# A change to a kernel

A Trainium2 kernel in raw Bass. Each change is traced through the code before it is run; then its result is given, and at the end why.

## The inputs

From the reference program:

~~~python
D_MODEL = 1024
BATCH = 1
SEQ = 512
DEPTH = 2
DEC_BATCH = 8
DEC_SEQ = 8
PAST_LEN = 2048
PAGE_SIZE = 128
N_MIXERS = 2
N_ATTN_LAYERS = (DEPTH + 1) // 2
N_GLA_LAYERS = DEPTH // 2
EPS = 1e-6
WINDOW = 128
HEAD_DIM = 64
N_HEADS = D_MODEL // HEAD_DIM
N_KV_HEADS = 4
GROUP = N_HEADS // N_KV_HEADS
Q_DIM = N_HEADS * HEAD_DIM
KV_DIM = N_KV_HEADS * HEAD_DIM
GLA_HEADS = 4
GLA_DK = D_MODEL // 2
GLA_DV = D_MODEL
GLA_DK_HEAD = GLA_DK // GLA_HEADS
GLA_DV_HEAD = GLA_DV // GLA_HEADS
GLA_GATE_RANK = 16
GLA_GATE_NORMALIZER = 16.0
GLA_CHUNK = 64
GLA_IN_DIM = 2 * GLA_DK + 2 * GLA_DV + GLA_GATE_RANK
D_FF = -(-(8 * D_MODEL) // (3 * 256)) * 256
kernel_name = 'swa_gla_hybrid_decode_step'
_drawn_inputs = setup_inputs
def setup_inputs(seed: int = 0) -> dict:
    key = jax.random.key(seed)
    ks = jax.random.split(key, 18)
    f32 = jnp.float32
    nrm = lambda k, shape, scale: jax.random.normal(k, shape, f32) * scale
    return {
        'x_prompt': nrm(ks[0], (BATCH, SEQ, D_MODEL), 1.0),
        'x_sample': nrm(ks[1], (DEC_BATCH, DEC_SEQ, D_MODEL), 1.0),
        'cache_k': nrm(ks[2], (N_ATTN_LAYERS, DEC_BATCH, WINDOW, N_KV_HEADS, HEAD_DIM), 1.0),
        'cache_v': nrm(ks[3], (N_ATTN_LAYERS, DEC_BATCH, WINDOW, N_KV_HEADS, HEAD_DIM), 1.0),
        'state_gla': nrm(ks[4], (N_GLA_LAYERS, DEC_BATCH, GLA_HEADS, GLA_DK_HEAD, GLA_DV_HEAD), 1.0),
        'norm_mix': 1.0 + nrm(ks[5], (DEPTH, D_MODEL), 0.05),
        'norm_ffn': 1.0 + nrm(ks[6], (DEPTH, D_MODEL), 0.05),
        'norm_final': 1.0 + nrm(ks[7], (D_MODEL,), 0.05),
        'w_attn_in': nrm(ks[8], (N_ATTN_LAYERS, D_MODEL, Q_DIM + 2 * KV_DIM), D_MODEL ** -0.5),
        'w_attn_out': nrm(ks[9], (N_ATTN_LAYERS, Q_DIM, D_MODEL), Q_DIM ** -0.5),
        'attn_sinks': nrm(ks[10], (N_ATTN_LAYERS, N_HEADS), 0.5),
        'w_gla_in': nrm(ks[11], (N_GLA_LAYERS, D_MODEL, GLA_IN_DIM), D_MODEL ** -0.5),
        'w_gla_gate_up': nrm(ks[12], (N_GLA_LAYERS, GLA_GATE_RANK, GLA_DK), GLA_GATE_RANK ** -0.5),
        'b_gla_gate': nrm(ks[13], (N_GLA_LAYERS, GLA_DK), 0.1),
        'gla_out_norm': 1.0 + nrm(ks[14], (N_GLA_LAYERS, GLA_DV_HEAD), 0.05),
        'w_gla_out': nrm(ks[15], (N_GLA_LAYERS, GLA_DV, D_MODEL), GLA_DV ** -0.5),
        'w_ffn_in': nrm(ks[16], (DEPTH, D_MODEL, 2 * D_FF), D_MODEL ** -0.5),
        'w_ffn_out': nrm(ks[17], (DEPTH, D_FF, D_MODEL), D_FF ** -0.5),
    }
def setup_inputs(seed=0):
    import zlib
    import numpy as np
    out = dict(_drawn_inputs(seed))
    spreads = {}
    factors = {}
    for name, (base, spread) in spreads.items():
        noise = np.random.default_rng([zlib.crc32(name.encode()), seed]).standard_normal(out[name].shape)
        drawn = base * np.exp(spread * noise) if base else spread * noise
        out[name] = __import__('jax').numpy.asarray(drawn.astype(out[name].dtype))
    for name, factor in factors.items():
        out[name] = (out[name] * factor).astype(out[name].dtype)
    return out
~~~

## The kernel

This version passes the check below. Parts that the changes do not touch are left out, as marked.

~~~python
from contextlib import ExitStack
import numpy as np
import concourse.bass as bass
from concourse import mybir
F32 = mybir.dt.float32
FR = mybir.dt.float32r
BF16 = mybir.dt.bfloat16
U8 = mybir.dt.uint8
WIDTH = {F32: 4, FR: 4, BF16: 2, U8: 1}
ALU = mybir.AluOpType
ACT = mybir.ActivationFunctionType
P = 128
D = 1024
KC = D // P
NP_TOK = 512
NB, NT = 8, 8
NS_TOK = NB * NT
N = NP_TOK + NS_TOK
H = N // 2
# ... lines 20 to 23 left out
NKV, GRP = 4, 4
# ... lines 25 to 38 left out
NBLK = 189
# ... lines 40 to 42 left out
VG_BANK = (4, 5, 6, 7, 3)
HI_PARTS = [(3, EARLY, True), (O_HALF, B_F2[0] + 24, False),
            (B_F2[0] + 24, B_F1[1] + 2, True), (B_F1[1] + 2, NBLK - 1, False)]
LATER = O_HALF - EARLY
STAGE = 4
PIECE = 256
WARM = 5
RING = 2
# ... lines 51 to 59 left out
        for ph, (f0, f1) in enumerate(PHASES):
# ... lines 61 to 69 left out
ORDER, IN_AT, DOWN_AT = block_order()
# ... lines 71 to 79 left out
COUNT = {n: i + 1 for i, n in enumerate(WHOLE)}
NOT_OWN = [n for n0, n1, own in HI_PARTS if not own for n in range(n0, n1) if n in COUNT] + [NBLK - 1]
# ... lines 82 to 106 left out
        self.sem = sem
# ... lines 108 to 116 left out
class Chain:
    def __init__(self, eng, sem):
        self.eng, self.sem, self.n = eng, sem, 0
    def link(self, ins):
        self.n += 1
        ins.then_inc(self.sem, 1)
        self.eng.wait_ge(self.sem, self.n)
# ... lines 124 to 127 left out
STEPS = attention_steps()
# ... lines 129 to 131 left out
ENDING = [d for d, step in enumerate(STEPS) if step[0] == "s" or step[2] == 1]
O_HALF_A, O_ALL = ENDING.index(STEPS.index(("s", 1))) + 1, len(ENDING)
def o_use(d):
    return min(j for j, last in enumerate(ENDING) if last >= d)
def attention_fills():
# ... lines 137 to 139 left out
    for (kind, m), (early, late) in room.items():
        parts = [(early, i) for i in ((0, 0, 2, 2) if early < 0 else (0, 0, 1, 2))]
        parts += [(late, i) for i in (0, 0, 1, 2)]
        for c, at in enumerate(parts):
# ... lines 144 to 147 left out
    for at, unit in zip(parts, units):
        out.setdefault(at, []).append(unit)
    return out
FILLS = attention_fills()
Q_DONE = {unit[1]: at for (at, _), units in FILLS.items() for unit in units if unit[0] == "q" and unit[2] == KC - 1}
O_DONE = {unit[1]: at for at, units in FILLS.items() for unit in units if unit[0] == "o" and unit[2] == 1}
# ... lines 154 to 160 stand in the diff
    for h in range(GH):
        out += head_blocks(h)
    return out
def head_blocks(h):
# ... lines 165 to 195 left out
def raw(ap):
    return ap.bitcast(F32)
def build(nc, io):
    with ExitStack() as es:
        def sem(name):
            return es.enter_context(nc.semaphore(name))
        arena = es.enter_context(nc.sbuf_tensor("arena", [P, 212800], U8))
        here = [16512]
        def at(name, off, shape, dt=F32):
            return nc.alloc_sbuf_tensor_at(name, shape, dt, offset=off)
# ... lines 206 to 215 left out
        wst = sb("wst", [P, STAGE, 1024])
        x_at.append(here[0])
        whi = sb("whi", [P, RING, 1024], FR)
        x_at.append(here[0])
        wlo = sb("wlo", [P, RING, 1024], FR)
        acc = sb("acc", [P, N])
        rbc = sb("rbc", [P, N])
# ... lines 223 to 225 left out
        mean1 = sb("mean1", [P, P])
        gains = sb("gains", [P, 5, KC])
        rcol = sb("rcol", [P, 8])
        scol = sb("scol", [P, 8])
        epsz = sb("epsz", [P, 2])
        epsc, zero = epsz[:, 0:1], epsz[:, 1:2]
# ... lines 232 to 245 left out
        hhi = at("hhi", hhi_at, [P, FC, N], FR)
        hlo = at("hlo", hlo_at, [P, FC, N], FR)
        tail = take(12480)
        assert here[0] <= 229312, here[0]
# ... lines 250 to 256 stand in the diff
        bhi = at("bhi", r1 + 18432, [P, 3, 4, H], FR)
        thi = at("thi", r2, [P, 4, 4, H], FR)
        t32 = at("t32", r2 + 18432, [P, 3, 4, H])
        tlo = at("tlo", r2 + 18432, [P, 3, 4, H], FR)
# ... lines 261 to 272 left out
        htraw = {i: at(f"h{i}raw", ht_at[j][1], q4) for i, j in (("T1", "T2"), ("T2", "T4"), ("T3", "T3"), ("T4", "T4"))}
        more_hi = at("more_hi", hlo_at + 9216, [P, 3, 512], FR)
        more_at = (hlo_at + 15360, tail + 8064, tail + 10112)
        more_lo = [at(f"more_lo{i}", off, [P, 512], FR) for i, off in enumerate(more_at)]
        more_sum = [at(f"more_sum{i}", off, [P, 512]) for i, off in enumerate(more_at[:2])]
        ring_sum = at("ring_sum", x_at[2], [P, RING, 1024])
# ... lines 279 to 283 left out
        bias = at("bias", r2, [P, 16, 256])
# ... lines 285 to 303 left out
        S = at("S", r2 + 11776, [P, NCH, DV])
# ... lines 305 to 320 left out
        ps = es.enter_context(nc.psum_tensor("ps", [P, 8, 512], F32))
# ... lines 322 to 330 left out
        arrived = [sem(f"weights_arrived{i}") for i in range(STAGE)]
        zeroed = sem("zero_written")
        hi_split = sem("weights_hi_split")
        act_split = sem("weights_hi_split_by_scalar")
# ... lines 335 to 337 left out
        x_new, sq_done, hi_done = sem("x_updated"), sem("squares_done"), sem("x_hi_done")
# ... lines 339 to 358 left out
        h_hi, h_lo = [sem("h_hi0"), sem("h_hi1")], [sem("h_lo0"), sem("h_lo1")]
        b_hi, b_lo = sem("hidden_B11_hi"), sem("hidden_B11_lo")
        d_add = [sem("down_added0"), sem("down_added1")]
        y_done, s_y = sem("y_done"), sem("y_stored")
# ... lines 363 to 369 stand in the diff
        pt_done, pt_read, pv_done = sem("probs_turned"), sem("probs_turned_copied"), sem("pv_done")
        o_hi, o_lo = sem("attn_o_hi"), sem("attn_o_lo")
        unit_done, unit_read = sem("out_unit_done"), sem("out_unit_read")
        even_done = sem("out_even_tile_done")
        silr_done, gates_ready = sem("silu_r_done"), sem("gates_ready")
        sums_spread, samples_spread = sem("sample_squares_spread"), sem("samples_spread")
        s_s0in, s_s0out, s_sp = sem("sample_states_loaded"), sem("sample_states_stored"), sem("prompt_state_stored")
        gp = Tally(sem("gla_tensor"), gla_tensor_events())
        gv = Tally(sem("gla_vector"), gla_vector_events())
# ... lines 379 to 385 stand in the diff
            if n == B_O1 + 2:
                return o1hi[:, :], o1lo[:, :]
            return whi[:, n % RING, :], wlo[:, n % RING, :]
        def used(n):
            return w_used, COUNT[n]
        def added(l, ph, m):
            return (x_new if ph == 2 else d_add[l]), x_updates(l, ph, m)
        def quarter(q, l):
            if q in ("S1", "S2", "A22"):
                i = ("S1", "S2", "A22").index(q)
                return more_hi[:, i, :], more_lo[i][:, :], more_sum[i][:, :] if i < 2 else None
            r = (B_F1[l] + (q in ("S3", "S4"))) % RING
            c = slice(512, 1024) if q in ("A12", "S4") else slice(0, 512)
            return whi[:, r, c], wlo[:, r, c], ring_sum[:, r, c]
# ... lines 400 to 410 left out
        def ring_free(eng, n):
            for l in range(2):
                for ph, u in zip(DOWN_OF, LAST):
                    if n in DOWN_AT[l][ph][0:2]:
                        return eng.wait_ge(product_done[7 if n == DOWN_AT[l][ph][1] else 2], ordinal(l, u))
            eng.wait_ge(*used(n - RING))
# ... lines 417 to 445 left out
        def _(sp):
            w = io["w_blocks"]
            def piece(i):
                c = slice(PIECE * i, PIECE * (i + 1))
                sp.dma_start(wst[:, 0, c], w[0][:, c]).then_inc(s_w0[i] if i < 3 else arrived[0], 16)
            def chunk(c):
                sp.dma_start(x[:, c, :], io["x"][:, c, :]).then_inc(s_x[c], 16)
# ... lines 453 to 459 left out
            sp.dma_start(wst[:, 1, :], w[1]).then_inc(arrived[1], 16)
            chunk(6)
            sp.dma_start(wst[:, 2, :], w[2]).then_inc(arrived[2], 16)
# ... lines 463 to 465 left out
            for name, t in consts:
                sp.dma_start(t[tuple(slice(None) for _ in t.shape)], io[name]).then_inc(s_const, 16)
            sp.dma_start(wst[:, 3, :], w[3]).then_inc(arrived[3], 16)
            sp.dma_start(bias[:, :, :], io["bias"]).then_inc(s_bias, 16)
            for n, (dst, name) in ((STAGE, (ktx[:, :, :, 0:WIN], "ktx")), (STAGE + 1, (Vc[:, :, :], "vc"))):
                sp.wait_ge(*split_of(n - STAGE))
                sp.dma_start(wst[:, n % STAGE, :], w[n]).then_inc(arrived[n % STAGE], 16)
                sp.dma_start(dst, io[name]).then_inc(s_ctx, 16)
            for b in range(4):
                r = slice(32 * b, 32 * b + 32)
                r0 = 64 * (b % 2)
                sp.dma_start(bm[r, :, :], io["bm"][r0:r0 + 32, b // 2::2, :]).then_inc(s_rows, 16)
                for gg in range(2):
                    h = slice(2 * gg, 2 * gg + 2)
                    sp.dma_start(sbias[r, h, :], io["sbias"][32 * gg:32 * gg + 32]).then_inc(s_rows, 16)
                    sp.dma_start(sinks[r, h], io["sinks"][32 * gg:32 * gg + 32]).then_inc(s_rows, 16)
            for n in range(STAGE + 2, O_HALF + STAGE):
                sp.wait_ge(*split_of(n - STAGE))
                if n < B_O0:
                    sp.dma_start(wst[:, n % STAGE, :], w[n]).then_inc(arrived[n % STAGE], 16)
                else:
                    m, c0 = B_O0 + (2 * n - 2 * B_O0) % KC, 512 * (n // O_HALF)
                    sp.dma_start(wst[:, n % STAGE, :].rearrange("p (t c) -> p t c", t=2),
                                 w[m:m + 2, :, c0:c0 + 512].rearrange("t p c -> p t c")
                                 ).then_inc(arrived[n % STAGE], 16)
            def stage_free(n):
                if n in COUNT:
                    sp.wait_ge(*split_of(n))
# ... lines 494 to 496 left out
                sp.wait_ge(summed["S3"], ordinal(l, u))
                if by_transfer(q, u):
                    sp.wait_ge(q_neg[q], transfers(q, l, u))
                else:
                    sp.wait_ge(*low_of(q, l, u))
# ... lines 502 to 513 stand in the diff
            def split(n):
                slot, own = n % STAGE, n in OWN
                if own:
                    pool.wait_ge(arrived[slot], 16 * (n // STAGE + 1))
                    pool.wait_ge(*used(B_O1 - 1 if n == B_O1 + 2 else n - RING))
                    nc.gpsimd.tensor_tensor(ring(n)[0], wst[:, slot, :], zero[:, :].broadcast_to([P, 1024]),
                                            ALU.add).then_inc(hi_split, 1)
                    pool.wait_ge(hi_split, OWN.index(n) + 1)
                else:
                    pool.wait_ge(act_split, NOT_OWN.index(n) + 1)
                hi, lo = ring(n)
                nc.gpsimd.tensor_tensor(lo, wst[:, slot, :], raw(hi), ALU.subtract).then_inc(w_split, 1)
            def quarter_low(q, l, u):
                hi, lo, _ = quarter(q, l)
                n = blocks_of(l, u)[q == "A22"]
                c = slice(0, 512) if q == "A11" else slice(512, 1024)
                if by_transfer(q, u):
                    pool.wait_ge(q_neg[q], transfers(q, l, u))
                    pool.dma_start(lo, io["w_blocks"][ORDER[n]][:, c], accum_op=ALU.add).then_inc(q_moved[q], 16)
                else:
                    pool.wait_ge(q_hi[q], ordinal(l, u))
                    nc.gpsimd.tensor_tensor(lo, wst[:, n % STAGE, c], raw(hi), ALU.subtract).then_inc(q_lo[q], 1)
            def ffn(l):
                for n in range(B_F1[l], IN_AT[l][N_DIRECT]):
                    split(n)
                for ph, us in zip(DOWN_OF, SERIES):
                    quarter_low("A11", l, us[0])
                    quarter_low("A12", l, us[0])
                    for u, nxt in zip(us, us[1:]):
                        quarter_low("A11", l, nxt)
# ... lines 544 to 550 stand in the diff
            for n in list(range(3, EARLY)) + list(range(O_HALF, B_F1[0])):
                split(n)
            ffn(0)
# ... lines 554 to 559 stand in the diff
            def three(out, stat, mov, start, stop, skip=False):
                mm(out, stat[0], mov[0], start=start, stop=False, skip_group_check=skip)
                mm(out, stat[0], mov[1], start=False, stop=False, skip_group_check=skip)
                return mm(out, stat[1], mov[0], start=False, stop=stop, skip_group_check=skip)
            def feature_block(b, n, src, c0, nch, first, last, fresh=None, part=None):
                lo, hi = part or (0, nch)
                w_hi, w_lo = ring(n)
                for c in range(lo, hi):
# ... lines 568 to 570 left out
                    for a in range(2):
                        s = slice(a * H, (a + 1) * H)
                        ins = three(ps[:, b + a, 0:H], (w_hi[:, w], w_lo[:, w]),
                                    (src[0][:, c0 + c, s], src[1][:, c0 + c, s]),
# ... lines 575 to 577 left out
            def tile(n, b, src, before=None):
# ... lines 579 to 581 left out
                feature_block(b, n, src, 0, KC, True, True).then_inc(w_used, 1)
# ... lines 583 to 662 left out
            def scores(d):
                if STEPS[d][0] == "p":
                    _, n, j = STEPS[d]
# ... lines 666 to 705 left out
            def values(d):
# ... lines 707 to 711 left out
                if STEPS[d][0] == "p":
                    _, n, j = STEPS[d]
# ... lines 714 to 798 left out
            def ffn(l):
# ... lines 800 to 856 left out
                def down(ph, m, c0, c1):
                    f0, f1 = PHASES[ph]
                    n = DOWN_AT[l][ph][m]
                    if c0 == 0:
                        pe.wait_ge(*split_of(n))
                        if m >= 2:
                            pe.wait_ge(*added(l, ph, m - 2))
# ... lines 864 to 867 left out
                    for c in range(c0, c1):
# ... lines 869 to 871 left out
                        for a in range(2):
                            s = slice(a * H, (a + 1) * H)
                            hi, lo = hidden_tile(f0 + c)
                            ins = three(ps[:, 2 * (m % 2) + a, 0:H], (whi[:, n % RING, w], wlo[:, n % RING, w]),
# ... lines 876 to 878 left out
                for ph, us in zip(DOWN_OF, SERIES):
# ... lines 880 to 883 left out
                    n_in = PHASES[ph][1] - PHASES[ph][0]
                    down(ph, 0, 0, 2)
                    left_up(before)
                    down(ph, 0, 2, n_in)
                    for m in range(1, KC - 2 if l and ph else KC):
                        down(ph, m, 0, n_in)
# ... lines 890 to 902 stand in the diff
                for i, src in enumerate((gs, sq)):
                    pe.wait_ge(sq_last, 2 * a + i + 1)
                    ins = token_sums(a, src, (False, True)[i])
                ins.then_inc(tok_sums, 1)
# ... lines 907 to 913 stand in the diff
                            pe.wait_ge(*split_of(n))
                            pe.wait_ge(*added(1, 2, m - 2))
# ... lines 916 to 933 stand in the diff
                if h == 0:
                    pe.wait_ge(gates_ready, 1)
                else:
                    pe.wait_ge(gv.sem, gv["v", h - 2] if h > 1 else gv["z", 0])
                b = 4 if h else 1
                for a in range(2):
                    ins = mm(ps[:, b + a, 0:H], wz[0:96, h, :], gds[0:96, a * H:(a + 1) * H], start=True, stop=True)
# ... lines 941 to 949 left out
            def scores_and_keys(h):
# ... lines 951 to 955 left out
                for t in range(NQB):
                    ts = slice(t * P, (t + 1) * P)
                    ins = mm(ps[:, 6, ts], k1[:, ts], q1[:, ts], start=True, stop=True)
                ins.then_inc(gp.sem, gp.one("at", h))
                mm(packed(ps[:, 7, 0:P]), k1s[:, :], q1[:, NP_TOK:N], start=True, stop=True).then_inc(gp.sem, gp.one("ats", h))
# ... lines 961 to 1075 left out
        def _(dve):
            chain = Chain(dve, v_chain)
            tt, ts, stt = nc.vector.tensor_tensor, nc.vector.tensor_scalar, nc.vector.scalar_tensor_tensor
# ... lines 1079 to 1115 left out
            def read_values(part, last_block, dst, c0, width, two=False):
                dve.wait_ge(*used(last_block))
                for t in range(TT):
                    m = P if part else min(P, N - t * P)
                    src = ps[0:m, 3 + t // 2, t % 2 * width:(t % 2 + 1) * width] if two else ps[0:m, VG_BANK[t], 0:width]
# ... lines 1121 to 1180 left out
            def biased(d):
# ... lines 1182 to 1185 left out
                if STEPS[d][0] == "p":
                    _, n, j = STEPS[d]
# ... lines 1188 to 1234 left out
            def sample_views(t, bank):
                gg, bh = divmod(t, 2)
                src = ps[:, bank, 0:P].rearrange("p (b j k) -> p j b k", b=4, j=GRP)
# ... lines 1238 to 1285 left out
            def ffn(l):
# ... lines 1287 to 1291 left out
                def up(f):
                    dve.wait_ge(*used(IN_AT[l][f] + 1))
                    dve.wait_ge(silu_done[l], TILES.index(f) + 1)
                    chain.link(tt(gs[:, :], gs[:, :], rbc[:, :], ALU.mult))
                    tt(halves(h32), pair(2), halves(gs), ALU.mult).then_inc(u_read[l], 1)
                def hidden_low(f):
                    dve.wait_ge(h_hi[l], whole_tiles(f))
                    hi, lo = hidden_tile(f)
                    tt(lo, flat_of(f), raw(hi), ALU.subtract).then_inc(h_lo[l], 1)
                def half_low(f):
                    j = f % 4
                    dve.wait_ge(b_hi, turn_of(l, f))
                    tt(h1lo[:, j, :], h32[:, 0:H], raw(h1hi[:, j, :]), ALU.subtract).then_inc(b_lo, 1)
                def hidden_sum(op, f):
# ... lines 1306 to 1319 left out
                    tt(out, a, b, ALU.subtract).then_inc(ht_sum[op], 1)
                def sum_of_hidden_low(op, f):
# ... lines 1322 to 1325 left out
                    tt(htlo[op][:, j, :], htraw[op][:, j, :], raw(hthi[op][:, j, :]), ALU.subtract).then_inc(ht_lo[op], 1)
# ... lines 1327 to 1338 left out
                def token_sum(op, a, b):
                    _, _, out = operand(op)
                    tt(out, a, b, ALU.subtract).then_inc(t_summed, 1)
                def operand_low(op):
                    hi, lo, flat = operand(op)
                    dve.wait_ge(op_hi, 7 * l + HIGHS.index(op) + 1)
                    tt(lo, flat, raw(hi), ALU.subtract).then_inc(op_lo[op], 1)
# ... lines 1346 to 1356 left out
                def sum_s1(u):
                    n = blocks_of(l, u)[1]
                    dve.wait_ge(arrived[n % STAGE], 16 * (n // STAGE + 1))
                    weight_sum("S1", u, stage(u, "21"), stage(u, "22"), ALU.add)
                def sum_s2(u):
                    n = blocks_of(l, u)[0]
                    dve.wait_ge(arrived[n % STAGE], 16 * (n // STAGE + 1))
# ... lines 1364 to 1368 left out
                def last_a22_low(u):
                    hi, lo, _ = quarter("A22", l)
                    dve.wait_ge(q_hi["A22"], ordinal(l, u))
                    tt(lo, stage(u, "22"), raw(hi), ALU.subtract).then_inc(q_lo["A22"], 1)
                def sum_low(q, u):
# ... lines 1374 to 1378 left out
                    tt(lo, flat, raw(hi), ALU.subtract).then_inc(q_lo[q], 1)
                def bank_of(u):
                    return 4 + ordinal(l, u) % 2
                def left_hidden(u):
# ... lines 1383 to 1385 left out
                    dve.wait_ge(silu_done[l], TILES.index(f) + 1)
                    tt(h32[:, 0:H], ps[:, bank_of(u), 0:H], gs[:, 0:H], ALU.mult).then_inc(seven_read, 1)
                def left_x(u):
                    dve.wait_ge(product_done[4], ordinal(l, u))
                    xm = x[:, 2 * u[2] + 1, 0:H]
                    tt(xm, ps[:, bank_of(u), 0:H], xm, ALU.add).then_inc(seven_read, 1)
                def top(u):
                    o = ordinal(l, u)
                    if u[0] == "in":
# ... lines 1395 to 1400 left out
                        tt(gs[:, 0:H], ps[:, 6, 0:H], kept[:, 0, :], ALU.add).then_inc(top_read, 1)
                        dve.wait_ge(product_done[3], o)
                        dve.wait_ge(copied[6], o)
                        tt(gs[:, H:N], ps[:, 7, 0:H], kept[:, 2, :], ALU.add).then_inc(top_read, 1)
# ... lines 1405 to 1412 left out
                    tt(xl, ps[:, 6, 0:H], xl, ALU.add).then_inc(top_read, 1)
                    dve.wait_ge(product_done[3], o)
                    tt(xr, ps[:, 7, 0:H], xr, ALU.add).then_inc(top_read, 1)
                def corner(u):
                    o = ordinal(l, u)
                    dve.wait_ge(copied[5], o)
                    if u[0] == "in":
# ... lines 1420 to 1422 left out
                        tt(h32[:, H:N], ps[:, bank_of(u), 0:H], kept[:, 1, :], ALU.add).then_inc(corner_read, 1)
                        return
                    xr = x[:, 2 * u[2] + 1, H:N]
                    chain.link(tt(xr, xr, kept[:, 1, :], ALU.add))
                    dve.wait_ge(product_done[7], o)
                    tt(xr, ps[:, bank_of(u), 0:H], xr, ALU.add).then_inc(corner_read, 1)
                def right_hidden(u):
                    f = u[1]
                    dve.wait_ge(silu_done[l], TILES.index(f) + 1)
                    dve.wait_ge(corner_read, ordinal(l, u))
                    out = htraw["T3"][:, f % 4, :] if in_halves(u) and first_half(f) else h32[:, H:N]
                    ins = tt(out, h32[:, H:N], gs[:, H:N], ALU.mult)
# ... lines 1435 to 1437 left out
                        hidden_sum("T2", f)
                        hidden_sum("T3", f)
                def down(ph, m):
                    dve.wait_ge(*used(DOWN_AT[l][ph][m]))
# ... lines 1442 to 1447 stand in the diff
                gate(0)
                normed_x(0, 4)
                up(0)
                normed_x(4, KC)
# ... lines 1452 to 1568 left out
            tt(gd[0:RANK, :].rearrange("p (a n) -> p a n", a=2), ps[0:RANK, 0:2, 0:H],
               rbc[0:RANK, :].rearrange("p (a n) -> p a n", a=2),
               ALU.mult).then_inc(tile_read.sem, tile_read.one("gate", 0))
# ... lines 1572 to 1575 left out
            tt(gds[32:32 + RANK, :], gd[0:RANK, :], raw(gds[0:RANK, :]), ALU.subtract).then_inc(gates_ready, 1)
# ... lines 1577 to 1614 left out
            def products(h):
                dve.wait_ge(tile_read.sem, tile_read["k", h])
                dve.wait_ge(ga.sem, ga["e1", h])
                tt(q1[:, :], q1[:, :], QK[:, 2 * h, :], ALU.mult).then_inc(gv.sem, gv.one("q1", h))
# ... lines 1619 to 1622 left out
            def carried(h):
                dve.wait_ge(ga.sem, ga["e3", h])
                tt(q2[:, :], q2[:, :], QK[:, 2 * h, :], ALU.mult).then_inc(gv.sem, gv.one("q2", h))
# ... lines 1626 to 1658 left out
                dve.wait_ge(gp.sem, gp["at", h])
# ... lines 1660 to 1745 left out
            for m in range(KC):
                dve.wait_ge(*used(B_O1 + m))
                add_projection(3, m)
                if m == 2:
# ... lines 1750 to 1787 stand in the diff
        def _(act):
            chain = Chain(act, a_chain)
            fn = nc.scalar.activation
            def chunk(t, m):
                return t[:, m, :] if isinstance(m, int) else t[:, bass.ds(m, 1), :]
            def gain(k, m):
                return gains[:, k, m:m + 1] if isinstance(m, int) else gains[:, k, bass.ds(m, 1)]
            def prepare(k, m, first=False):
                if k:
                    act.wait_ge(x_new, m + (KC * (k - 1) + 1))
                if k < 4:
                    fn(chunk(xhi, m), chunk(x, m), ACT.Copy, scale=gain(k, m)).then_inc(hi_done, 1)
                if k or not first:
                    act.wait_ge(acc_done, m + KC * k)
                fn(sq[:, :] if isinstance(m, int) else sq[:, :].unsqueeze(1), chunk(x, m),
                   ACT.Square).then_inc(sq_done, 1)
            def rms(k, b, columns):
                act.wait_ge(norm_mm, k + 1)
                ins = fn(halves(std), pair(b), ACT.Sqrt, bias=epsc[:, :])
                if columns:
                    fn(scol[:, 0:NQB], ps[:, 2, 0:2 * NQB].rearrange("p (t e) -> p t e", e=2)[:, :, 0], ACT.Sqrt,
                       bias=epsc[:, :])
                    m = P if k == 2 else NS_TOK
                    ins = fn(scol[0:m, NQB:TT], ps[0:m, 2, 2 * NQB:2 * NQB + 1], ACT.Sqrt, bias=epsc[0:m, :])
                ins.then_inc(std_done, 1)
            def early(n):
                act.wait_ge(arrived[n % STAGE], 16 * (n // STAGE + 1))
                act.wait_ge(w_used, n - (RING - 1))
                fn(whi[:, n % RING, :], wst[:, n % STAGE, :], ACT.Copy).then_inc(early_hi, 1)
            act.dma_start(gains[:, :, :], io["gains"]).then_inc(s_gain, 16)
            for c in range(1, KC, 2):
                act.dma_start(x[:, c, :], io["x"][:, c, :]).then_inc(s_x[c], 16)
            act.wait_ge(zeroed, 1)
            fn(scol[:, 7:8], zero[:, :], ACT.Copy)
            def high(m):
                act.wait_ge(s_x[m], 16)
                fn(xhi[:, m, :], x[:, m, :], ACT.Copy, scale=gains[:, 0, m:m + 1]).then_inc(hi_done, 1)
            def squares(m):
                if m:
                    act.wait_ge(acc_done, m)
                fn(sq[:, :], x[:, m, :], ACT.Square).then_inc(sq_done, 1)
            for m in range(4):
                act.wait_ge(s_w0[m] if m < 3 else arrived[0], 16)
                c = slice(PIECE * m, PIECE * (m + 1))
                fn(whi[:, 0, c], wst[:, 0, c], ACT.Copy).then_inc(first_hi, 1)
# ... lines 1833 to 1838 left out
            fn(whi[:, 1, :], wst[:, 1, :], ACT.Copy).then_inc(first_hi, 1)
            for m in range(4, KC):
                high(m)
                squares(m - 1)
                if m == KC - 2:
                    act.wait_ge(arrived[2], 16)
                    act.wait_ge(w_used, 1)
                    fn(whi[:, 0, :], wst[:, 2, :], ACT.Copy).then_inc(first_hi, 1)
# ... lines 1847 to 1850 left out
            fn(bias[:, :, :], bias[:, :, :], ACT.Copy, scale=-1.0).then_inc(bias_turned, 1)
            act.dma_start(io["k_kept"], io["k_cache"][:, NT:WIN, :]).then_inc(s_out, 16)
            act.dma_start(io["v_kept"], io["v_cache"][:, NT:WIN, :]).then_inc(s_out, 16)
# ... lines 1854 to 1856 left out
            fn(sbias[:, :, :], sbias[:, :, :], ACT.Copy, scale=-1.0).then_inc(bias_turned, 1)
            act.wait_ge(tile_read.sem, tile_read["K", 1])
            act.dma_start(io["k_new"], KT[:, :, NP_TOK - WIN:N]).then_inc(s_out, 16)
            act.dma_start(io["v_new"][0:P, :], V[:, NQB - 1, :]).then_inc(s_out, 16)
            act.dma_start(io["v_new"][P:P + NS_TOK, :], V[0:NS_TOK, NQB, :]).then_inc(s_out, 16)
# ... lines 1862 to 1883 left out
            def o_high(d):
# ... lines 1885 to 1887 left out
                if STEPS[d][0] == "p":
                    n = STEPS[d][1]
                    fn(hhi[:, n, 0:NP_TOK], ps[:, bank, :], ACT.Copy).then_inc(o_hi, 1)
                else:
                    gg, bh = divmod(STEPS[d][1], 2)
                    src = ps[:, bank, 0:P].rearrange("p (b j k) -> p j b k", b=4, j=GRP)
                    tok = slice(NP_TOK + 32 * bh, NP_TOK + 32 * bh + 32)
                    fn(hhi[:, GRP * gg:GRP * (gg + 1), tok].rearrange("p j (b k) -> p j b k", b=4), src,
                       ACT.Copy).then_inc(o_hi, 1)
            def late_split(n):
                act.wait_ge(arrived[n % STAGE], 16 * (n // STAGE + 1))
                ring_free(act, n)
                fn(whi[:, n % RING, :], wst[:, n % STAGE, :], ACT.Copy).then_inc(act_split, 1)
# ... lines 1901 to 1921 left out
            def ffn(l):
# ... lines 1923 to 1943 left out
                def operand_high(op):
                    hi, _, flat = operand(op)
# ... lines 1946 to 2048 left out
            for dst, name in ((q1[:, 0:NQB * P], "cm"), (q2[:, :], "scanm")):
                act.dma_start(dst, io[name]).then_inc(s_glac, 16)
            for j in range(4):
                r, q = slice(32 * j, 32 * j + SPREAD), slice(SPREAD * j, SPREAD * j + SPREAD)
                act.dma_start(k1[r, 0:NS_TOK], io["cms"][q, :]).then_inc(s_glac, 16)
                act.dma_start(k1[r, NS_TOK:NS_TOK + 2], io["km1"][q, 2 * j:2 * j + 2]).then_inc(s_glac, 16)
            rms(2, 0, True)
            def log_term(h):
# ... lines 2057 to 2059 left out
                fn(t2[:, :], t2[:, :], ACT.Exp, scale=-1.0).then_inc(ga.sem, ga.one("exp", h))
                act.wait_ge(ga.sem, ga["exp", h])
                fn(t2[:, :], t2[:, :], ACT.Ln, bias=1.0).then_inc(ga.sem, ga.one("ln", h))
            def decays(h):
# ... lines 2064 to 2067 left out
                fn(q1[:, :], t1[:, :], ACT.Exp, scale=g).then_inc(ga.sem, ga.one("e1", h))
                fn(k1[:, :], t1[:, :], ACT.Exp, scale=-g).then_inc(ga.sem, ga.one("e2", h))
                act.wait_ge(gv.sem, gv["d2", h])
                fn(k2[:, :], t2[:, :], ACT.Exp, scale=g).then_inc(ga.sem, ga.one("ek", h))
# ... lines 2072 to 2074 left out
            def decay_in(h):
# ... lines 2076 to 2078 left out
                fn(q2[:, :], bb[:, h % 2, :], ACT.Exp, scale=1.0 / 16.0).then_inc(ga.sem, ga.one("e3", h))
# ... lines 2080 to 2083 left out
            act.dma_start(S0[:, :, :], io["s0"][0]).then_inc(s_s0in, 16)
            def output_hi(h):
                for d, y in enumerate((t1, t2)):
                    act.wait_ge(gv.sem, gv[f"yt{d}", h])
                    fn(hhi[:, 2 * h + d, :], y[:, :], ACT.Copy).then_inc(ga.sem, ga.one(f"hi{d}", h))
            def turned_keys(h):
# ... lines 2090 to 2094 left out
                fn(ke[:, NQB, :], ps[:, 5, 0:P], ACT.Copy).then_inc(ga.sem, ga.one("ke", h))
# ... lines 2096 to 2108 left out
            for h in range(GH):
                ahead = head_blocks(h)
                nxt = h + 1 < GH
                for j in range(4):
# ... lines 2113 to 2117 left out
                    if j == 0:
                        if h:
                            act.wait_ge(gv.sem, gv["v", h - 1])
                            act.dma_start(io["s_sample"][h - 1], S0[:, :, :]).then_inc(s_s0out, 16)
# ... lines 2122 to 2124 left out
                    if j == 1:
                        if h:
                            act.wait_ge(s_s0out, 16 * h)
                            act.dma_start(S0[:, :, :], io["s0"][h]).then_inc(s_s0in, 16)
                        turned_keys(h)
                    if j == 2:
# ... lines 2131 to 2133 left out
                        act.dma_start(io["s_prompt"][h], S[:, NCH - 1, :]).then_inc(s_sp, 16)
# ... lines 2135 to 2137 left out
            for m in range(KC):
                prepare(3, m, m == 0)
            act.wait_ge(gv.sem, gv["v", GH - 1])
            act.dma_start(io["s_sample"][GH - 1], S0[:, :, :]).then_inc(s_s0out, 16)
# ... lines 2142 to 2152 stand in the diff
    t["epsc"] = np.full((P, 1), EPS, f)
    t["mean1"] = np.full((P, P), 1.0 / D, f)
    t["ident"] = np.eye(P, dtype=f)
    dist = np.arange(P)[:, None] + WIN - np.arange(2 * WIN)[None]
    ok = (dist >= 0) & (dist <= WIN)
    heads = [8 * (n // 4) + 4 * hd + n % 4 for n in range(8) for hd in range(2)]
    t["bias"] = np.stack([np.where(ok, -SLOPES[h] * dist.astype(f), f(NEG)).astype(f) for h in heads], 1)
# ... lines 2160 to 2166 left out
    t["km1"] = (np.arange(NS_TOK)[:, None] // NT == np.arange(NB)[None]).astype(f)
    s, q = np.arange(P)[:, None], np.arange(P)[None]
    t["cm"] = np.tile(((s // CH == q // CH) & (s <= q)).astype(f), (1, 4))
    s, q = np.arange(NS_TOK)[:, None], np.arange(NS_TOK)[None]
# ... lines 2171 to 2179 left out
def weight_blocks(w_attn_in, w_attn_out, w_gla_in, w_gla_out, w_ffn_in, w_ffn_out):
    out = []
    def add(a):
# ... lines 2183 to 2213 left out
def kernel(x_prompt, x_sample, cache_k, cache_v, state_gla, norm_mix, norm_ffn, norm_final,
# ... lines 2215 to 2240 left out
    io = {k: nc.dram_tensor(k + "_in", v.shape, mybir.dt.from_np(v.dtype), kind="ExternalInput").ap()
# ... lines 2242 to 2245 left out
    for k, shape in outs.items():
        io[k] = nc.dram_tensor(k + "_out", shape, F32, kind="ExternalOutput").ap()
# ... lines 2248 to 2260 left out
~~~

## The check

Each version is built for the chip and then run in the instruction-level simulator with its race detector on. The run must end, and the outputs must be finite and agree with the reference within bounds. A version can fail by a data race, a semaphore race, a deadlock, NaN or inf, wrong values, a read of memory that it has not written, or a refusal by the build. The simulator fills memory that was never written with NaN and refuses most reads of bytes that still belong to an earlier tile.

## Change 1, to the kernel above

~~~diff
--- before.py
+++ after.py
@@ -154,7 +154,9 @@
 SPLIT_AT = {6 + i: 2 * i - 1 for i in range(10)}
 O_BANK = (4, 2, 0)
 LATE_SPLIT_AT = {16: ND - 1, 17: ND}
-COLS = [(c * P, min(P, H - c * P)) for c in range(-(-H // P))]
+TOKENS = (slice(0, 3 * P), slice(3 * P, N))
+COLS = ([(c * P, P) for c in range(3)], [(0, P), (P, NS_TOK)])
+BY_POOL = (0, 1, 2)
 LAST_TILES = (KC - 2, KC - 1)
 def tiles_in_order():
     out = [("K", 0), ("K", 1)] + [("Q", n) for n in range(8)] + [("gate", 0), ("q", 0), ("k", 0)]
@@ -250,7 +252,7 @@
         gs = at("gs", tail, [P, N])
         h32 = at("h32", tail + 2304, [P, N])
         kept = at("kept", tail + 4608, [P, 3, H])
-        diags = [at("diag0", tail + 2304, [P, len(COLS), P]), at("diag1", tail + 4608, [P, len(COLS), P])]
+        diags = [at("diag0", tail + 2304, [P, 3, P]), at("diag1", tail + 4608, [P, 3, P])]
         r1, r2 = hhi_at + KC * N * 4, hlo_at + KC * N * 4
         xn = at("xn", r1, [P, KC, N])
         xnl = at("xnl", r1, [P, KC, N], FR)
@@ -363,7 +365,9 @@
         last_half = sem("last_tile_half_done")
         last_read, sq_last = sem("last_tile_read"), sem("last_squares_done")
         tok_sums, tok_std, diag_done = sem("token_sums_done"), sem("token_rms_done"), sem("diagonal_done")
-        rb_done = sem("inv_rms_spread")
+        rb_done, rb_copied = sem("inv_rms_spread"), sem("inv_rms_copied")
+        x_gained, y_pool = sem("last_x_gained"), sem("y_by_gpsimd")
+        late_lows = sem("last_blocks_lo")
         v_chain, a_chain = sem("vector_chain"), sem("scalar_chain")
         s_ktx = sem("new_keys_placed")
         sc_done, sm_done, ex_done, pr_done = sem("scores_done"), sem("scores_biased"), sem("exp_done"), sem("probs_done")
@@ -379,7 +383,11 @@
         ga = Tally(sem("gla_scalar"), gla_scalar_events())
         v_read = Tally(sem("v_tiles_read"), [(part, t) for part in range(3) for t in range(TT)])
         block = es.enter_context(nc.Block())
+        def by_vector(n):
+            return n >= DOWN_AT[1][2][2]
         def split_of(n):
+            if by_vector(n):
+                return late_lows, n - DOWN_AT[1][2][2] + 1
             return ((w_split, n + 1) if n < EARLY else (early_split, n + 1 - EARLY) if n < O_HALF
                     else (w_split, COUNT[n] - LATER))
         def ring(n):
@@ -502,12 +510,9 @@
             for n in range(O_HALF + STAGE, NBLK):
                 stage_free(n - STAGE)
                 sp.dma_start(wst[:, n % STAGE, :], w[ORDER[n]]).then_inc(arrived[n % STAGE], 16)
-            for m in range(KC):
-                sp.wait_ge(y_done, m + 1)
-                sp.dma_start(io["y"][:, m, 0:H], x[:, m, 0:H]).then_inc(s_y, 16)
-            for m in range(KC):
-                sp.wait_ge(y_done, KC + m + 1)
-                sp.dma_start(io["y"][:, m, H:N], x[:, m, H:N]).then_inc(s_y, 16)
+            for i, (a, m) in enumerate([(0, m) for m in range(3, KC)] + [(1, m) for m in range(KC)]):
+                sp.wait_ge(y_done, i + 1)
+                sp.dma_start(io["y"][:, m, TOKENS[a]], x[:, m, TOKENS[a]]).then_inc(s_y, 16)
             sp.wait_ge(s_y, 16 * 2 * KC)
         @block.gpsimd
         def _(pool):
@@ -544,7 +549,8 @@
                         quarter_low("A22", l, u)
                         quarter_low("A12", l, nxt)
                     for n in DOWN_AT[l][ph]:
-                        split(n)
+                        if not by_vector(n):
+                            split(n)
             nc.gpsimd.memset(zero[:, :], 0.0).then_inc(zeroed, 1)
             pool.wait_ge(zeroed, 1)
             pool.wait_ge(w_split, 3)
@@ -554,6 +560,11 @@
             for n in range(B_VG, B_F1[1]):
                 split(n)
             ffn(1)
+            pool.wait_ge(rb_copied, 1)
+            for i, m in enumerate(BY_POOL):
+                pool.wait_ge(x_gained, i + 1)
+                nc.gpsimd.tensor_tensor(x[:, m, TOKENS[0]], x[:, m, TOKENS[0]], rbc[:, TOKENS[0]], ALU.mult
+                                        ).then_inc(y_pool, 1)
         @block.tensor
         def _(pe):
             mm = nc.tensor.matmul
@@ -890,13 +901,14 @@
                 if l:
                     last_down()
             def token_sums(a, src, last):
-                for c, (t0, m) in enumerate(COLS):
-                    ins = mm(ps[0:m, 4 + a, 2 * c:2 * c + 2], src[:, a * H + t0:a * H + t0 + m], mean1[:, 0:2],
+                for c, (t0, m) in enumerate(COLS[a]):
+                    t0 += TOKENS[a].start
+                    ins = mm(ps[0:m, 4 + a, 2 * c:2 * c + 2], src[:, t0:t0 + m], mean1[:, 0:2],
                              start=last is None and c == 0, stop=last is True, skip_group_check=True)
                 return ins
             def spread(a, bank):
                 pe.wait_ge(diag_done, a + 1)
-                for c, (t0, m) in enumerate(COLS):
+                for c, (t0, m) in enumerate(COLS[a]):
                     ins = mm(ps[:, bank, t0:t0 + m], mean1[0:m, :], diags[a][0:m, c, 0:m], start=True, stop=True)
                 ins.then_inc(rb_done, 1)
             def last_sums(a):
@@ -907,7 +919,7 @@
             def last_down():
                 f0, f1 = PHASES[2]
                 for a in range(2):
-                    s = slice(a * H, (a + 1) * H)
+                    s, n_tok = TOKENS[a], TOKENS[a].stop - TOKENS[a].start
                     for i, m in enumerate(LAST_TILES):
                         n = DOWN_AT[1][2][m]
                         if a == 0:
@@ -916,18 +928,19 @@
                         for c in range(f1 - f0):
                             hi, lo = hidden_tile(f0 + c)
                             w = slice(c * P, (c + 1) * P)
-                            ins = three(ps[:, 2 * i + a, 0:H], (whi[:, n % RING, w], wlo[:, n % RING, w]),
+                            ins = three(ps[:, 2 * i + a, 0:n_tok], (whi[:, n % RING, w], wlo[:, n % RING, w]),
                                         (hi[:, s], lo[:, s]), c == 0, c == f1 - f0 - 1)
-                            if a == 1 and i == 0 and c == 3:
-                                last_sums(0)
-                            if a == 1 and i == 1 and c == 4:
-                                spread(0, 6)
                         ins.then_inc(last_half, 1)
+                        if a == 1 and i == 0:
+                            last_sums(0)
                     if a == 0:
                         pe.wait_ge(acc_done, KC * 5 - 2)
                         for half in range(2):
                             token_sums(half, acc, None)
+                spread(0, 6)
                 last_sums(1)
+                pe.wait_ge(last_read, 2)
+                spread(0, 2)
                 spread(1, 7)
             ffn(0)
             def gate_pre(h):
@@ -1442,6 +1455,11 @@
                     if ph:
                         dve.wait_ge(seven_read, ordinal(l, LAST[1]))
                     tt(cols(x, m), pair(2 * (m % 2)), cols(x, m), ALU.add).then_inc(added(l, ph, m)[0], 1)
+                    if l and ph:
+                        n = DOWN_AT[1][2][m + 2]
+                        dve.wait_ge(act_split, NOT_OWN.index(n) + 1)
+                        tt(wlo[:, n % RING, :], wst[:, n % STAGE, :], raw(whi[:, n % RING, :]), ALU.subtract
+                           ).then_inc(late_lows, 1)
                     if ph:
                         prepare(k + 1, m, m == 0)
                 first, second = UNITS[0:2]
@@ -1750,38 +1768,40 @@
                     sequence_states(GH - 1)
             ffn(1)
             def last_tile(a, i):
-                s, m, o = slice(a * H, (a + 1) * H), LAST_TILES[i], 2 * a + i + 1
+                s, m, o = TOKENS[a], LAST_TILES[i], 2 * a + i + 1
                 dve.wait_ge(last_half, o)
-                tt(x[:, m, s], ps[:, 2 * i + a, 0:H], x[:, m, s], ALU.add).then_inc(last_read, 1)
+                tt(x[:, m, s], ps[:, 2 * i + a, 0:s.stop - s.start], x[:, m, s], ALU.add).then_inc(last_read, 1)
                 dve.wait_ge(last_read, o)
                 tt((gs, sq)[i][:, s], x[:, m, s], x[:, m, s], ALU.mult).then_inc(sq_last, 1)
             def diagonal(a):
                 dve.wait_ge(tok_std, a + 1)
                 col = 4 * a
-                nc.vector.reciprocal(rcol[:, col:col + 2], scol[:, col:col + 2])
-                chain.link(nc.vector.reciprocal(rcol[0:COLS[2][1], col + 2:col + 3],
-                                                scol[0:COLS[2][1], col + 2:col + 3]))
-                for c, (_, m) in enumerate(COLS):
+                if a == 0:
+                    chain.link(nc.vector.reciprocal(rcol[:, 0:3], scol[:, 0:3]))
+                else:
+                    nc.vector.reciprocal(rcol[:, 4:5], scol[:, 4:5])
+                    chain.link(nc.vector.reciprocal(rcol[0:NS_TOK, 5:6], scol[0:NS_TOK, 5:6]))
+                for c, (_, m) in enumerate(COLS[a]):
                     ins = ts(diags[a][0:m, c, 0:m], ident[0:m, 0:m], rcol[0:m, col + c:col + c + 1], float(D),
                              ALU.mult, ALU.mult)
                 ins.then_inc(diag_done, 1)
             def scaled(a, m):
-                s = slice(a * H, (a + 1) * H)
-                stt(x[:, m, s], x[:, m, s], gains[:, 4, m:m + 1], ps[:, 6 + a, 0:H], ALU.mult, ALU.mult
+                s = TOKENS[a]
+                stt(x[:, m, s], x[:, m, s], gains[:, 4, m:m + 1], ps[:, 6 + a, 0:s.stop - s.start], ALU.mult, ALU.mult
                     ).then_inc(y_done, 1)
             dve.wait_ge(acc_done, KC * 5 - 2)
             last_tile(0, 0)
             last_tile(0, 1)
             last_tile(1, 0)
             diagonal(0)
+            last_tile(1, 1)
             dve.wait_ge(rb_done, 1)
-            last_tile(1, 1)
-            for m in range(3):
+            scaled(0, 3)
+            scaled(0, 4)
+            diagonal(1)
+            for m in range(5, KC):
                 scaled(0, m)
-            diagonal(1)
-            for m in range(3, KC):
-                scaled(0, m)
-            dve.wait_ge(rb_done, 2)
+            dve.wait_ge(rb_done, 3)
             for m in range(KC):
                 scaled(1, m)
         @block.scalar
@@ -2142,11 +2162,19 @@
             act.wait_ge(s_s0out, 16 * GH)
             act.wait_ge(s_sp, 16 * GH)
             ffn(1)
-            for a in range(2):
-                act.wait_ge(tok_sums, a + 1)
-                fn(scol[:, 4 * a:4 * a + 2], ps[:, 4 + a, 0:4:2], ACT.Sqrt, bias=epsc[:, :])
-                fn(scol[0:COLS[2][1], 4 * a + 2:4 * a + 3], ps[0:COLS[2][1], 4 + a, 4:5], ACT.Sqrt,
-                   bias=epsc[0:COLS[2][1], :]).then_inc(tok_std, 1)
+            act.wait_ge(sq_done, KC * 4 + len(BY_POOL))
+            for m in BY_POOL:
+                fn(x[:, m, TOKENS[0]], x[:, m, TOKENS[0]], ACT.Copy, scale=gains[:, 4, m:m + 1]).then_inc(x_gained, 1)
+            act.wait_ge(tok_sums, 1)
+            fn(scol[:, 0:3], ps[:, 4, 0:6:2], ACT.Sqrt, bias=epsc[:, :]).then_inc(tok_std, 1)
+            act.wait_ge(tok_sums, 2)
+            fn(scol[:, 4:5], ps[:, 5, 0:1], ACT.Sqrt, bias=epsc[:, :])
+            fn(scol[0:NS_TOK, 5:6], ps[0:NS_TOK, 5, 2:3], ACT.Sqrt, bias=epsc[0:NS_TOK, :]).then_inc(tok_std, 1)
+            act.wait_ge(rb_done, 2)
+            fn(rbc[:, TOKENS[0]], ps[:, 2, TOKENS[0]], ACT.Copy).then_inc(rb_copied, 1)
+            for i, m in enumerate(BY_POOL):
+                act.wait_ge(y_pool, i + 1)
+                act.dma_start(io["y"][:, m, TOKENS[0]], x[:, m, TOKENS[0]]).then_inc(s_y, 16)
 def tables():
     f = np.float32
     t = {}
~~~

### Trace

1. Hunks in order.
 - Constants: `COLS` becomes two lists over `TOKENS` (0:384, 384:576); `BY_POOL = (0, 1, 2)`.
 - `diags`: middle dimension 3, at tail+2304 and tail+4608.
 - New semaphores `rb_copied`, `x_gained`, `y_pool`, `late_lows`.
 - `by_vector` and `split_of`: the blocks from `DOWN_AT[1][2][2]` on are counted by `late_lows`.
 - SP: y stores become 5 + 8, by `y_done`.
 - Pool: skips those splits; at the end multiplies x[0..2] by `rbc`.
 - PE: `token_sums`, `spread`, `last_down` use the new token ranges; a new spread into bank 2, and the in-loop sums move.
 - DVE `down`: new low split after each add in the last phase.
 - DVE tail: the new widths, `diagonal`, `scaled` order, `rb_done` 3.
 - ACT: gains x[0..2], takes roots, copies bank 2 to `rbc`, stores three y pieces.

2. Shapes. N = 576, H = 288. The old `COLS` was (0,128),(128,128),(256,32), length 3, so diag sizes are unchanged at 3*128*4 = 1536 bytes per partition; tail+2304..3840 and tail+4608..6144. `COLS[1]` = (0,128),(128,64): 192 tokens, equal to 576-384. `n_tok` 384 and 192 both fit a 512-column bank.

3. Banks of `last_down`. `2*i+a` gives a=0: banks 0, 2; a=1: banks 1, 3. Before these, `down(ph, m, ...)` for m = 0..5 uses banks `2*(m%2)+a`: m=4 in banks 0 and 1, m=5 in 2 and 3. The new first write to bank 0 is guarded by `pe.wait_ge(*added(1, 2, m - 2))` inside the printed `if a == 0`, m=6 waiting on the add of 4 and m=7 on 5. These adds read both banks of each pair through `pair(2 * (m % 2))`, so banks 1 and 3 are free as well. Closed.

4. Is a same-bank read met in the tail? `last_tile(a,i)` reads bank 2i+a after `last_half` >= 2a+i+1; PE increments in order (0,0),(0,1),(1,0),(1,1). Those values match. `spread(0, 2)` writes bank 2, whose last reader is `last_tile(0,1)`, o = 2; `pe.wait_ge(last_read, 2)` covers it, and `last_read` increments come only from DVE in order. That closes the reuse of bank 2.

5. Banks 4 and 5 for `token_sums`. The start flag is set only for `last is None and c == 0`, clearing the bank's bits over the quadrants written. For a=0, m=128 with all quadrants; for a=1, c=0 has m=128 as well. Columns 2c:2c+2 are then fresh: c=1 with m=64 overwrites where bits are clear. Then gs and sq passes add. Are banks 4 and 5 free of earlier readers? The left product bank_of is 4 or 5; DVE reads those in `left_x` and `corner`, and the same first writes existed before at the same place, after `acc_done >= 38`. DVE issues the acc additions after those reads in its queue, but the wait list on these banks stands partly in left-out lines; nothing in the diff moves this first write. The extents at columns 0:6 and 0:4 stay in the same banks.

6. Bank 6 for `spread(0, 6)`. Previously bank 6 also took spread 0 and bank 7 spread 1. Readers: `top` reads 6 and 7 during products, and DVE's diag work follows them in time. `diag_done` follows DVE's whole ffn, and `last_read`/`sq_last` increments come later than the `top_read` ones. PE's position before this is unchanged in kind.

7. PE order against deadlock. After a=1,i=0: `last_sums(0)` waits `sq_last` 1 and 2, which DVE supplies after last_half 1 and 2. Both are already issued by PE. Then a=1,i=1 runs with no wait, then `spread(0, 6)` waits `diag_done` 1. DVE: last_tile(0,0), (0,1), (1,0) (last_half 3), diagonal(0) needs `tok_std` 1; ACT gives it after `tok_sums` 1. Before that ACT waits `sq_done >= KC*4 + 3` = 35 and does three gains. DVE then last_tile(1,1) needs last_half 4, issued. `rb_done` 1 follows.
 PE next: `last_sums(1)` waits `sq_last` 3 and 4: supplied by last_tile(1,0) and (1,1). Then spread(0,2) increments `rb_done` to 2, `spread(1, 7)` waits `diag_done` 2, from diagonal(1), which needs tok_std 2 from ACT, which needs tok_sums 2. ACT then waits `rb_done` 2, available without DVE. No cycle.

8. `spread` increments: `rb_done` 1 = bank 6, 2 = bank 2, 3 = bank 7. `scaled(0,..)` waits 1 and reads bank 6; ACT waits 2 and reads bank 2; `scaled(1,..)` waits 3 and reads `6 + a` = 7. All from PE, whose matmuls complete in order. Agrees.

9. `spread(0, 2)` calls `pe.wait_ge(diag_done, 1)` again and reads diag0, still unaltered. Does diagonal(1) overwrite something? diag1 is elsewhere, over `kept` (tail+4608). `kept` was last read by `corner`, before in DVE order; by ACT writers before those reads. diag0 lies over `h32`, which both old and new write at the same time. Closed by the addresses in step 2.

10. scol and rcol. a=0 roots scol 0:3 from `ps[:, 4, 0:6:2]`, three columns 0, 2, 4, the spots of c=0..2. a=1: scol 4:5 from column 0, and 64 rows of column 2 into 5:6. `diagonal` reads rcol col+c: 0,1,2 and 4,5. In the a=1 branch the first reciprocal (4:5) has no semaphore, and the second is linked; the reader `ts` for c=0 uses rcol[:,4:5], written by the unlinked one. Is that ordered? The old code was built alike: an unlinked reciprocal of col:col+2 followed by a linked one, then ts reading col. The DVE finishes its queue strictly in order, and the wait on the later completion with one instruction between covers the earlier. The Trainium skill says one intervening DVE op removes the stale read. Scol 7 holds the warm-up value and is untouched. ACT's unlinked first Sqrt for a=1 is followed by an incrementing one on the same strict FIFO queue. Closed on that ordering.

11. Scale factor. `ts` multiplies by D and mean1 entries are 1/D, so the spread sums to the inverse root for each token in bank 6, 2 and 7. For Pool tokens: x * gain (ACT) * rbc (copied from bank 2). That equals `stt` with gains and bank 6. Gain index 4 in both. Values agree.

12. Could ACT's gain of x[:, m, 0:384] run before other readers of x finish? Final readers of x[0..2]: the DVE add, then the squares by ACT `prepare(4, m)`, k = 4, `fn(sq, chunk(x, m), Square).then_inc(sq_done)`. For k=4 no xhi is made. `sq_done >= 35` = squares of blocks 0, 1, 2 for k=4 done, provided the counter begins k=4 at 32; four earlier rounds of 8 give 32. These are issued on ACT itself. Does any later unit alter x[0..2]? `left_x`, `top`, `corner` write x at 2*u[2] and 2*u[2]+1 for product units of the series; these add within phase ph over a set of m. In the last phase, the `down` adds of m give x_new, after which prepare squares them, so x[m] is final then. The order of `x_new` waits in `prepare` (`m + 25`) guards it. Closed by `act.wait_ge(sq_done, ...)`.

13. `sq` and `gs`. last_tile writes gs for i=0 and sq for i=1, by token range. Sq's previous user: ACT squares into sq for k=4, m up to 5, read by DVE into acc. `dve.wait_ge(acc_done, KC * 5 - 2)` = 38 closes that. gs was last read by left_hidden/right_hidden on DVE.

14. `rbc` write by ACT of columns 0:384. Earlier readers: DVE's `up` gs*rbc, normed_x and gate for ffn(1). They precede, in DVE order, the `diag_done` chain that leads to rb_done 2. A race detector that tracks semaphores and in-order completion sees last reads finished well before. Does anything else use rbc in the tail? `scaled` reads PSUM, not rbc. Closed. Pool reads rbc after `rb_copied` 1.

15. Pool tail: `tensor_tensor` on SBUF operands, in place, no PSUM; legal. It waits `x_gained` i+1. Cross-core partition reads: each core reads its own partitions. ACT waits `y_pool` and stores with s_y += 16, 3 stores; SP has 5 + 8 = 13 with s_y. Total 16 = 2*KC, matching `sp.wait_ge(s_y, 16 * 2 * KC)`, met only when all are complete. s_y incremented from two queues, waited only at the full total.

16. SP order: (0,3)..(0,7), then (1,0)..(1,7). DVE y_done order: scaled(0,3), (0,4), (0,5..7), (1,0..7). Matches i+1. `scaled(0, 6)` uses x of tile 6 over 0:384, from `last_tile(0,0)`, read-after-write with waits on last_read. scaled(1, m) on m=0..2 writes columns 384:576, disjoint from ACT and Pool's 0:384.

17. x[:, 7, 384:] add from last_tile(1,1): DVE waits last_read 4 before its square, so scaled(1,7) is ordered.

18. Low splits by DVE. `by_vector(n)` is n >= DOWN_AT[1][2][2]; if the phase's down blocks are the last eight, 181..188, then these are 183..188, six blocks. The loop `if l and ph:` for m=0..5 makes blocks of index m+2 = 2..7: six, in order. `range(1, KC - 2 if l and ph else KC)` on PE and the DVE loop's range stands partly out of sight. Is m=6,7 reachable in DVE's `down`? DOWN_AT[1][2][8] would raise; the m=6,7 adds are done by `last_tile`, so the DVE loop stops at 5. `late_lows` count: n-183+1 =1..6. PE's waits for m>=2 get `late_lows` m-1.

19. Ordering of that low. It needs wst arrived: `act_split` >= index+1 implies ACT's `late_split` read the same stage slot after arrived. It needs wlo ring slot free: `late_split` calls `ring_free`, which waits `used(n - 2)`; block index m+2 replaces block m, and `dve.wait_ge(*used(DOWN_AT[l][ph][m]))` begins DVE `down`. So wlo is free directly. Does `NOT_OWN` hold each n? The list holds HI_PARTS' last range, B_F1[1]+2 to NBLK-1, if n in COUNT, plus NBLK-1: yes for 183..188.

20. Does ACT reach late_split for m+2 before needing DVE further? ACT's late_split n waits `used(n-2)`, from PE `down(m)`. PE's down(m) waits low of m, given by DVE in `down(m-2)`. DVE's `down(m)` waits used(m), then adds, then waits act_split for m+2. ACT's queue between: prepare(4, m) waits `x_new` for m and `acc_done`. DVE's acc update in `prepare(k+1, m, ...)` comes after the low split. If ACT issues prepare(4, m) before late_split(m+2): prepare waits acc_done m+32, which DVE gives in its own prepare for m-1, in the earlier trip. No cycle; x_new for m is given before the split wait. If ACT issues late_split(m+2) after prepare(4, m+1), that would wait x_new m+1, behind DVE's split wait. ACT's ffn order is left out, lines 1923 to 2048, so this is not seen. In the passing code Pool needed the split for PE's down(m+2), whose used precedes x_new(m+2), so an order one later would have been permissible there.

21. `stage_free` on SP: `if n in COUNT: sp.wait_ge(*split_of(n))`, which goes through `split_of`, so slot reuse waits DVE for these. With NBLK=189, SP frees n-4 up to 184, so blocks 183, 184 are waited in `late_lows`. SP loads 187 and 188 after `late_lows` 1 and 2, made in DVE trips m=0 and 1. DVE trip 4 then needs act_split of 187; SP does not depend on later DVE trips. Closed.

22. Does another user of `w_split` counts suffer? `COUNT[n]` counts all WHOLE blocks in order, and the removed ones are the last; earlier ordinals hold. `used` uses COUNT, unchanged. Pool's `split` would have used `w_split` for nothing after them. Other waits by direct w_split counts on the last blocks, if any, are not shown. `OWN` covers ranges with own true, none after B_F1[1]+2.

23. DVE legality: tt wlo (FR) = wst - raw(whi), SBUF, all 128 partitions, same start quadrant. Output FR rounding on write, as Pool had. wlo slot n%2: the DVE write follows PE reads of block m through `used`. Hi read: `act_split` semaphore. Is act_split incremented by ACT solely? `late_split` only is printed. Closed.

24. PE `last_down` for (a=1) still reads whi and wlo of 187/188: nothing overwrites them. Tile 0 of hidden is unaltered by tail buffers; gs/h32/kept are separate from hidden.

25. Waits of the last read of `std`, `norm_mm` are untouched. ACT's gain adds no overlap with `tok_sums`. ACT Copy with scale AP is used elsewhere. ACT's PSUM read of bank 2 while PE writes bank 7, DVE reads bank 6: separate banks. ACT reads bank 4 while PE writes bank 5 in `last_sums(1)`? separate; PE starts it after tok_sums 1. DVE reading bank 3 in last_tile(1,1) while PE writes bank 6: separate.

26. Forecast: a pass. The riskiest new access is DVE's wlo split inside `down`, closed for data by `dve.wait_ge(act_split, NOT_OWN.index(n) + 1)` and the `used` wait; the rest of the risk is ACT's unseen order of late_split against prepare(4, m+1), a deadlock if it sits later.

Verdict before the run: it passes the check (chance of passing: 77 in 100).

### Result

The version passed the check. It also gave the right result on a Trainium2 chip.

## Why change 1 passed

A near version failed with a data race:

~~~text
PsumBankConflict: PSUM bank conflict (core 0): Activation READ(ps) and the earlier DVE READ(ps) both use PSUM bank 6, partitions 0-31, and nothing orders them: the earlier instruction is DVE instruction #1521 and engine Activation is only synchronized with DVE instructions through #1517.
[cut]
~~~

From that version to this one:

~~~diff
--- before.py
+++ after.py
@@ -940,4 +940,6 @@
                 spread(0, 6)
                 last_sums(1)
+                pe.wait_ge(last_read, 2)
+                spread(0, 2)
                 spread(1, 7)
             ffn(0)
@@ -1800,5 +1802,5 @@
             for m in range(5, KC):
                 scaled(0, m)
-            dve.wait_ge(rb_done, 2)
+            dve.wait_ge(rb_done, 3)
             for m in range(KC):
                 scaled(1, m)
@@ -2166,9 +2168,9 @@
             act.wait_ge(tok_sums, 1)
             fn(scol[:, 0:3], ps[:, 4, 0:6:2], ACT.Sqrt, bias=epsc[:, :]).then_inc(tok_std, 1)
-            act.wait_ge(rb_done, 1)
-            fn(rbc[:, TOKENS[0]], ps[:, 6, TOKENS[0]], ACT.Copy).then_inc(rb_copied, 1)
             act.wait_ge(tok_sums, 2)
             fn(scol[:, 4:5], ps[:, 5, 0:1], ACT.Sqrt, bias=epsc[:, :])
             fn(scol[0:NS_TOK, 5:6], ps[0:NS_TOK, 5, 2:3], ACT.Sqrt, bias=epsc[0:NS_TOK, :]).then_inc(tok_std, 1)
+            act.wait_ge(rb_done, 2)
+            fn(rbc[:, TOKENS[0]], ps[:, 2, TOKENS[0]], ACT.Copy).then_inc(rb_copied, 1)
             for i, m in enumerate(BY_POOL):
                 act.wait_ge(y_pool, i + 1)
~~~

The easiest place to break is the second reader of the spread inverse roots. ACT copies them to `rbc` for Pool while DVE's `scaled(0, 3)` and `scaled(0, 4)` read them from bank 6, and nothing orders the two. Here PE writes the values twice: `spread(0, 6)` for DVE and `spread(0, 2)` for ACT. `fn(rbc[:, TOKENS[0]], ps[:, 2, TOKENS[0]], ACT.Copy)` keeps ACT out of bank 6, and `dve.wait_ge(rb_done, 3)` moves DVE's last wait up for the extra increment.

The near version had ACT wait `rb_done` 1 and read `ps[:, 6, TOKENS[0]]`. DVE passes the same value and reads bank 6 too. The message names both as reads of bank 6 and says ACT is synchronized with DVE only through #1517, while the read is #1521; that this is a `scaled(0, ...)` is likely, not stated. The deciding rule is in the message and in the Trainium skill on PSUM: two engines on one bank and quadrant collide even as readers.

Reuse of bank 2 is safe: its last reader, `last_tile(0, 1)`, increments `last_read` to 2, and `pe.wait_ge(last_read, 2)` precedes the spread.

The trace in hindsight. Step 25 decided it: ACT on bank 2, DVE on bank 6, PE on bank 7, with step 4 closing bank 2's reuse.

Step 7 is false in "available without DVE": `rb_done` 2 comes from `spread(0, 2)`, which follows `last_sums(1)` with its waits for `sq_last` 3 and 4, `last_read` 2 and `diag_done` 1, all raised by DVE. The conclusion stands, since DVE raises these without needing ACT's copy.

Step 20 rested on ACT's left-out `ffn` order. The pass settles that no deadlock lies there. Steps 5, 18 and 22 also leaned partly on lines not printed.

To carry over. When a change gives a second engine a read of a PSUM result that another engine already reads, check that the two reads are ordered or lie in different banks, and recount the later waits if an extra write raises the semaphore.
